# A change to a kernel

A Trainium2 kernel in raw Bass. Each change is traced through the code before it is run; then its result is given, and at the end why.

## The inputs

From the reference program:

~~~python
D_MODEL = 1024
BATCH = 1
SEQ = 512
DEPTH = 2
CHUNK = 64
Q_BLOCK = 128
A_WIDTH = D_MODEL // 2
CONV_WIDTH = 31
B_WIDTH = D_MODEL // 2
LRU_BLOCKS = 8
LRU_BLOCK_DIM = B_WIDTH // LRU_BLOCKS
LRU_CONV_WIDTH = 4
LRU_C = 8.0
IN_WIDTH = 2 * A_WIDTH + 2 * B_WIDTH
DIFF_HEADS = D_MODEL // 128
DIFF_HEAD_DIM = 64
DIFF_V_DIM = 2 * DIFF_HEAD_DIM
QK_WIDTH = DIFF_HEADS * 2 * DIFF_HEAD_DIM
V_WIDTH = DIFF_HEADS * DIFF_V_DIM
ROPE_THETA = 10000.0
D_FF = ((8 * D_MODEL // 3 + 255) // 256) * 256
LN_EPS = 1e-5
DN_ALPHA = (2 * DEPTH) ** 0.25
DN_BETA = (8 * DEPTH) ** -0.25
N_EVEN = (DEPTH + 1) // 2
N_ODD = DEPTH // 2
NEG_INF = -1e30
HEAD_DIM = 64
H_SB = 4
H_FOX = 4
H_MLA = 4
H_DIL = 4
N_HEADS_OUT = H_SB + H_FOX + H_MLA + H_DIL
D_MIX = N_HEADS_OUT * HEAD_DIM
MLA_Q_LORA = 256
MLA_KV_LORA = 128
MLA_NOPE = 64
MLA_ROPE = 32
MLA_V = HEAD_DIM
DIL_BRANCHES = ((128, 1), (512, 4), (2048, 16))
N_BR = len(DIL_BRANCHES)
N_SB = 3 * H_SB * HEAD_DIM
N_GROUPS = 4
TOP_K = 2
def setup_inputs(seed=0):
    out = dict(first_inputs(seed))
    for name, value in second_inputs(seed + 1).items():
        if name != "x":
            out[name + "_2"] = value
    return out
def setup_inputs(seed=0):
    import zlib
    import numpy as np
    out = dict(_drawn_inputs(seed))
    spreads = {}
    factors = {'even_b_in': 3.58,
     'even_conv_b': 4.077,
     'even_cnorm_g': 5.371,
     'even_cnorm_b': 6.999,
     'even_lru_conv_b': 3.647,
     'even_b_a': 42.303,
     'even_b_x': 33.098,
     'odd_subln_g': 5.683,
     'b_forget_2': 8.0,
     'g_cq_2': 8.0,
     'g_ckv_2': 5.064,
     'g_head_2': 3.994,
     'b_group_2': 23.966,
     'b_expert_2': 8.0}
    for name, (base, spread) in spreads.items():
        noise = np.random.default_rng([zlib.crc32(name.encode()), seed]).standard_normal(out[name].shape)
        drawn = base * np.exp(spread * noise) if base else spread * noise
        out[name] = __import__('jax').numpy.asarray(drawn.astype(out[name].dtype))
    for name, factor in factors.items():
        out[name] = (out[name] * factor).astype(out[name].dtype)
    return out
~~~

## The kernel

This version passes the check below. Parts that the changes do not touch are left out, as marked.

~~~python
from contextlib import ExitStack, contextmanager
import numpy as np
# ... lines 3 to 8 stand in the diff
AX = mybir.AxisListType
P = 128
T = 512
D = 1024
DT = D // P
QB = T // P
DEPTH = 2
FF = 2816
FT = FF // P
AT = 4
CONV = 31
LCONV = 4
HEADS1 = 8
ALPHA = (2 * DEPTH) ** 0.25
# ... lines 23 to 26 left out
EXPERTS = 16
# ... lines 28 to 34 stand in the diff
DIL_K, SB_K, FOX_K = 12, 18, 20
DIL_V, SB_V, FOX_V = 22, 28, 30
# ... lines 37 to 43 stand in the diff
C_ID, C_ONE, C_HALF, C_ROT, C_ROTM = 0, 128, 256, 384, 512
# ... lines 45 to 51 left out
def columns(table):
    at, out = 0, {}
# ... lines 54 to 59 left out
class Counts:
    def __init__(self, eng):
        self.eng, self.n, self.turns = eng, {}, []
    def of(self, event, scale=1, more=0):
        total = self.n.get(event, 0) * scale + more
        for reg, per in self.turns:
            if per.get(event):
                total = reg * (per[event] * scale) + total
        return total
    def add(self, event, k=1):
        self.n[event] = self.n.get(event, 0) + k
    @contextmanager
    def loop(self, turns, per):
        before = dict(self.n)
        with self.eng.Fori(0, turns) as i:
            self.turns.append((i, per))
            yield i
            self.turns.pop()
        for event in self.n:
            assert self.n[event] - before.get(event, 0) in (0, per.get(event, 0)), (event, self.n, before, per)
        self.n = {e: before.get(e, 0) + turns * per.get(e, 0) for e in {**self.n, **per}}
def steps_of(kind):
    plan = []
    for qb in range(QB):
        if kind == "dil":
            lo = max(qb - 1, 0)
# ... lines 86 to 90 left out
        else:
            rows = {"sb": 64, "fox": 66, "mla": 96}[kind]
# ... lines 93 to 99 left out
def t_turns(kind):
    values = 3 if kind == "dil" else 1
    return 2 * (values + sum(-(-len(blocks_of(kind, s)) // 4) for s in steps_of(kind)))
PAIR = {"steps": 2 * QB}
STAGED = {"dil": 9, "diff": 3, "sb": 3, "fox": 7, "mla": 4}
def build(nc, a, out):
    es = ExitStack()
    with es:
        def sb(name, *shape, dt=F32):
            return es.enter_context(nc.sbuf_tensor("sb_" + name, list(shape), dt))
# ... lines 110 to 132 stand in the diff
        rec = shared[:, :, :].rearrange("p a t -> p (a t)")[:, 0:AT * 520].rearrange("p (j t) -> p j t", t=520)
# ... lines 134 to 137 left out
        ps = es.enter_context(nc.psum_tensor("ps", [P, 8, T], F32))
# ... lines 139 to 144 stand in the diff
        layer_in = sem("layer_in")
        gates_in = sem("gates_in")
        sg_ready = sem("sg_ready")
        norm_sum = sem("norm_sum")
        norm_dev = sem("norm_dev")
        norm_sq = sem("norm_sq")
        norm_var = sem("norm_var")
        norm_inv = sem("norm_inv")
        norm_rstd = sem("norm_rstd")
        norm_out = sem("norm_out")
        rot_full = [sem(f"rot_full{b}") for b in range(2)]
        rot_free = [sem(f"rot_free{b}") for b in range(2)]
        staged = [sem(f"staged{b}") for b in range(2)]
        scored = sem("scored")
        kept = sem("kept")
        max_ready = sem("max_ready")
        exp_done = sem("exp_done")
        p_ready = sem("p_ready")
        o_full = sem("o_full")
        o_free = sem("o_free")
        t_full = sem("t_full")
        t_free = sem("t_free")
        fox_rows = sem("fox_rows")
        kept_gate = sem("kept_gate")
        route_in = sem("route_in")
        route_exp = sem("route_exp")
        spread_in = sem("spread_in")
        spread_full = [sem(f"spread_full{b}") for b in range(2)]
        spread_free = [sem(f"spread_free{b}") for b in range(2)]
        out_done = sem("out_done")
        ENGINES = 3
        def settle(e):
            e.sem_inc(settled, 1)
        def phase_wait(e, c):
# ... lines 179 to 184 stand in the diff
            phase_wait(e, c)
# ... lines 186 to 213 stand in the diff
                    m = e.matmul(ps[:, 4, :], avg, data(j), start=j == 0, stop=j == n - 1)
# ... lines 215 to 225 left out
        def norm_dve(e, c, data, n, width, eps, centred=False, each=False, scaled=None):
# ... lines 227 to 232 left out
            for g in range(n if each else 1):
# ... lines 234 to 243 left out
                for j in [g] if each else range(n):
                    if scaled:
                        e.scalar_tensor_tensor(data(j), data(j), scaled(j), row, ALU.mult, ALU.mult)
                    else:
                        e.tensor_tensor(data(j), data(j), row, ALU.mult).then_inc(norm_out, 1)
        def norm_act(e, c, data, n, centred=False, each=False, final=None):
# ... lines 250 to 264 left out
        def x_tile(j):
            return x[:, j, :]
        def o_tile(j):
            return o[:, j, :]
        def affine(params, gain, shift):
            def final(e, j, src):
                e.activation(x[:, j, :], src(j), ACT.Identity, bias=params[:, shift + j:shift + j + 1],
                             scale=params[:, gain + j:gain + j + 1])
# ... lines 273 to 443 left out
        def attend_dve(e, c, kind, pairs, o_first):
# ... lines 445 to 450 left out
            with c.loop(pairs, per_turn(kind)) as i:
                for what, t in order(kind):
# ... lines 453 to 471 left out
                    elif what == "head":
# ... lines 473 to 479 left out
                        for s, seg in enumerate(segs):
                            col = 4 + s if kind == "dil" else s
# ... lines 482 to 518 left out
        def route_dve(e, c):
# ... lines 520 to 554 left out
            e.tensor_tensor(route[:, :, RW:RW + 1], route[:, :, RMAX + 1:RMAX + 2], route[:, :, RMAX:RMAX + 1],
                            ALU.subtract).then_inc(route_in, 1)
# ... lines 557 to 600 left out
        def spread_pe(e, c):
            for k in range(EXPERTS):
                e.wait_ge(spread_in, c.of("spread", 2, k + 1))
                e.wait_ge(spread_free[k % 2], c.of("spread", 1, k // 2 + 1))
# ... lines 605 to 609 left out
        def spread_act(e, c):
            for k in range(EXPERTS):
                e.wait_ge(spread_full[k % 2], c.of("spread", 1, k // 2 + 1))
                e.copy(big[:, GATE + k, :], ps[:, 1 + k % 2, :]).then_inc(spread_free[k % 2], 1)
            c.add("spread", EXPERTS // 2)
        block = es.enter_context(nc.Block())
# ... lines 616 to 622 stand in the diff
        def _(e):
            c = Counts(e)
            def load(dst, src, s):
# ... lines 626 to 632 stand in the diff
            load(masks[:, :], a["masks"], const_in)
# ... lines 634 to 646 left out
            with c.loop(LAYERS2, LAYER) as l:
# ... lines 648 to 660 left out
                e.wait_ge(fox_rows, c.of("fox", 8 * 16, 8 * 16))
# ... lines 662 to 668 left out
                load_tiles(e, c, 2, lambda i, b: a["w_out2"][l, i * RING + b], DT * P)
# ... lines 670 to 682 stand in the diff
            phase_wait(e, c)
            load(out, x[:, :, :], out_done)
            e.wait_ge(out_done, 16)
        @block.tensor
# ... lines 687 to 706 stand in the diff
                for g in range(2):
                    m = e.matmul(ps[:, 4 * g + j, :], gates_w[:, AT * g + j, :], big[:, 12 + j, :], start=True, stop=True)
                m.then_inc(sg_ready, 1)
# ... lines 710 to 720 stand in the diff
            attend_pe(e, c, "diff", HEADS1 // 2)
# ... lines 722 to 728 stand in the diff
            with c.loop(LAYERS2, LAYER) as l:
# ... lines 730 to 736 stand in the diff
# ... lines 737 to 739 left out
# ... lines 740 to 747 stand in the diff
# ... lines 748 to 751 left out
# ... lines 752 to 783 stand in the diff
                ln(o_tile)
        @block.scalar
        def _(e):
            c = Counts(e)
            e.sem_inc(exp_done, SETS)
            def ln(data, params, gain, shift):
                f = affine(params, gain, shift)
                norm_act(e, c, data, DT, centred=True, final=lambda e, j: f(e, j, data))
# ... lines 792 to 810 stand in the diff
            e.activation(small[:, 8:12], p1[:, COL1["lam"]:COL1["lam"] + AT], ACT.Abs)
            e.drain()
# ... lines 813 to 825 stand in the diff
            for j in range(AT):
# ... lines 827 to 835 left out
            norm_act(e, c, lambda j: big[:, 8 + j, :], AT, centred=True,
# ... lines 837 to 848 stand in the diff
            attend_act(e, c, "diff", HEADS1 // 2)
# ... lines 850 to 871 stand in the diff
# ... lines 872 to 881 left out
                e.activation(g, g, ACT.Ln, bias=1.0).then_inc(kept_gate, 1)
# ... lines 883 to 886 left out
# ... lines 887 to 892 stand in the diff
                attend_act(e, c, "fox", 2)
                attend_act(e, c, "sb", 2)
# ... lines 895 to 915 stand in the diff
        def _(e):
            c = Counts(e)
            def ln(data):
                norm_dve(e, c, data, DT, D, LN_EPS, centred=True)
# ... lines 920 to 950 stand in the diff
            def taps(src, width, weights, bias, dst):
                for j in range(AT):
                    e.tensor_scalar(dst(j), src(j, 0), col(weights, j), col(bias, j), ALU.mult, ALU.add)
                for k in range(1, width):
                    e.drain()
                    for j in range(AT):
                        e.scalar_tensor_tensor(dst(j), src(j, k), col(weights, AT * k + j), dst(j), ALU.mult, ALU.add)
# ... lines 958 to 972 stand in the diff
# ... lines 973 to 1000 left out
            for j in range(AT):
                e.tensor_tensor_scan(root[:, j, :], h[:, j, :], gi[:, j, :], 0.0, ALU.mult, ALU.add)
# ... lines 1003 to 1013 stand in the diff
            attend_dve(e, c, "diff", HEADS1 // 2, 0)
# ... lines 1015 to 1035 stand in the diff
                phase(e, c)
# ... lines 1037 to 1043 left out
                e.wait_ge(kept_gate, c.of("fox", 1, 1))
# ... lines 1045 to 1049 left out
                e.memset(big[64:65, FOX_C, :], 1.0)
# ... lines 1051 to 1059 stand in the diff
                rope_dve(e, c, 2, cosm, sinm, lambda i, b: i * 2 + (MLA_Q + b))
# ... lines 1061 to 1065 left out
                phase(e, c)
# ... lines 1067 to 1093 stand in the diff
    r = np.zeros((P, P), np.float32)
    for start, width in rows:
        half = width // 2
# ... lines 1097 to 1100 left out
def constants():
# ... lines 1102 to 1127 left out
    tabs[ROPE0:ROPE1, 2, :], tabs[ROPE0:ROPE1, 3, :] = np.tile(cos, (2, 1)), np.tile(sin, (2, 1))
    return masks, consts, tabs
def by_tile(w, cols=P):
    *lead, k, n = w.shape
    m = len(lead)
# ... lines 1133 to 1138 stand in the diff
    return np.ascontiguousarray(np.concatenate(parts, axis=1))
def lay_out(i):
# ... lines 1141 to 1144 left out
    b_in = g["even_b_in"][0].reshape(16, P)[order].reshape(-1)
    gates = np.zeros((P, 2 * AT, P), np.float32)
# ... lines 1147 to 1158 left out
    at = {"sb": 0, "fox": 768, "f": 1536, "cq": 1540, "ckv": 1796, "kr": 1924, "dil": 1956}
# ... lines 1160 to 1176 left out
    return {
# ... lines 1178 to 1184 stand in the diff
    }
# ... lines 1186 to 1196 left out
~~~

## The check

Each version is built for the chip and then run in the instruction-level simulator with its race detector on. The run must end, and the outputs must be finite and agree with the reference within bounds. A version can fail by a data race, a semaphore race, a deadlock, NaN or inf, wrong values, a read of memory that it has not written, or a refusal by the build. The simulator fills memory that was never written with NaN and refuses most reads of bytes that still belong to an earlier tile. The race detector takes semaphore waits and drains, with what follows from them, as order. Queue order serves between TensorE's matmuls and transposes, except in the row-tile case below; on another engine it does not order a compute instruction's write after an earlier compute instruction's read, whatever the distance. It also counts as data races, when nothing orders them, two engines on one PSUM bank and 32-partition quadrant, reads included; two matmuls from different row tiles of one tiling mode into one bank and quadrant; and two Pool instructions in which different Q7 cores both read or both write the same 16 partitions, the cores being counted from each operand's start partition. A wait on an engine's compute instruction covers its earlier compute instructions. Most reads of SBUF or PSUM bytes last written under another tensor's name are refused, padding included.

## Change 1, to the kernel above

~~~diff
--- before.py
+++ after.py
@@ -3,6 +3,7 @@
 import concourse.bass as bass
 from concourse import mybir
 F32 = mybir.dt.float32
+F32R = mybir.dt.float32r
 U32 = mybir.dt.uint32
 ALU = mybir.AluOpType
 ACT = mybir.ActivationFunctionType
@@ -28,7 +29,7 @@
 GROUPS = 4
 ET = 4
 RING = 4
-SLOT = FT * P
+SLOT = FT * P // 2
 BIG = 34
 LAYERS2 = 2
 DIL_Q, SB_Q, FOX_Q, CQ = 0, 6, 8, 10
@@ -37,7 +38,7 @@
 CKV, MISC = 32, 33
 W_IN2_GROUPS = 9
 MLA_Q, MLA_KV, FOX_C = 0, 12, 22
-HID, GATE = 0, 4
+GATE = 0
 ROPE0, ROPE1 = 64, 96
 M_BAND, M_TRI, M_MOD4, M_MOD16, M_CHUNK, M_STRICT, M_KEEP = 0, 128, 256, 768, 1280, 1408, 1536
 M_COLS = 1664
@@ -110,23 +111,39 @@
         def sem(name):
             return es.enter_context(nc.semaphore(name))
         x = sb("x", P, DT, T)
-        o = sb("o", P, DT, T)
-        big = sb("big", P, BIG, T)
-        shared = sb("shared", P, 10, T)
         ring = sb("ring", P, RING, SLOT)
+        w_hi = sb("w_hi", P, 2, SLOT, dt=F32R)
+        w_lo = sb("w_lo", P, 2, SLOT, dt=F32R)
         tabs = sb("tabs", P, 4, T)
         masks = sb("masks", P, M_COLS)
         consts = sb("consts", P, C_COLS)
         p1 = sb("p1", P, NP1)
         p2 = sb("p2", P, NP2)
-        probs = sb("probs", P, 2, 1280)
-        probs_t = sb("probs_t", P, 10, P)
-        scan = sb("scan", P, T)
-        vtok = sb("vtok", P, 1024)
         stat = sb("stat", P, 2, 16)
         small = sb("small", P, 40)
         route = sb("route", P, QB, 96)
         picks = sb("picks", P, QB, 8, dt=U32)
+        arena = es.enter_context(nc.sbuf_tensor("arena", [P, 2560 + 1280 + 512 + 1024 + (BIG + 10 + DT) * T], F32))
+        base = nc.sbuf_base - 4 * arena.shape[1]
+        def at(name, offset, *shape, dt=F32):
+            return nc.alloc_sbuf_tensor_at("at_" + name, list(shape), dt, offset=base + 4 * offset)
+        probs = at("probs", 0, P, 2, 1280)
+        probs_t = at("probs_t", 2560, P, 10, P)
+        scan = at("scan", 3840, P, T)
+        vtok = at("vtok", 4352, P, 1024)
+        big_at = 5376
+        big = at("big", big_at, P, BIG, T)
+        shared_at = big_at + BIG * T
+        shared = at("shared", shared_at, P, 10, T)
+        o_at = shared_at + 10 * T
+        o = at("o", o_at, P, DT, T)
+        h_hi = at("h_hi", 0, P, FT, T, dt=F32R)
+        h_lo = at("h_lo", FT * T, P, FT, T, dt=F32R)
+        h_raw = shared[:, 0:2, :]
+        high = (at("high_hi", shared_at + 2 * T, P, DT, T, dt=F32R), at("high_lo", o_at, P, DT, T, dt=F32R))
+        low = (at("low_hi", big_at + 16 * T, P, DT, T, dt=F32R), at("low_lo", big_at + 24 * T, P, DT, T, dt=F32R))
+        eh_hi = at("eh_hi", shared_at + 2 * T, P, ET, T, dt=F32R)
+        eh_lo = at("eh_lo", shared_at + 6 * T, P, ET, T, dt=F32R)
         sq = shared
         st_q, st_k, st_v = shared[:, 0:3, :], shared[:, 3:6, :], shared[:, 6:9, :]
         u_buf = o[:, :, :].rearrange("p a t -> p (a t)")[:, 0:AT * 544].rearrange("p (j t) -> p j t", t=544)
@@ -139,6 +156,11 @@
         w_full = [sem(f"w_full{b}") for b in range(RING)]
         tile_done = [sem(f"tile_done{b}") for b in range(RING)]
         bank_free = [sem(f"bank_free{b}") for b in range(RING)]
+        hi_done = [sem(f"hi_done{b}") for b in range(RING)]
+        slot_split = [sem(f"slot_split{b}") for b in range(RING)]
+        act_hi = sem("act_hi")
+        act_split = sem("act_split")
+        hid_done = sem("hid_done")
         phase_done = sem("phase_done")
         const_in = sem("const_in")
         settled = sem("settled")
@@ -179,6 +201,7 @@
             e.wait_ge(phase_done, c.of("phase", ENGINES))
             settle(e)
         def phase(e, c):
+            settle(e)
             e.drain()
             e.sem_inc(phase_done, 1)
             c.add("phase")
@@ -186,28 +209,118 @@
         def load_tiles(e, c, groups, srcs, width):
             with c.loop(groups, {"group": 1}) as i:
                 for b in range(RING):
-                    e.wait_ge(tile_done[b], c.of("group", 1, 1))
+                    e.wait_ge(slot_split[b], c.of("group", 1, 1))
                     src = srcs(i, b)
                     e.dma_start(ring[:, b, 0:width], src).then_inc(w_full[b], 16)
                 c.add("group")
-        def mul_tiles(e, c, groups, kt, rhs, rows=P):
+        def split_act(e, c, width, b, ahead):
+            e.wait_ge(w_full[b], c.of("group", 16, 16 + 16 * ahead))
+            e.activation(w_hi[:, b % 2, 0:width], ring[:, b, 0:width], ACT.Copy).then_inc(hi_done[b], 1)
+        def split_dve(e, c, width, b, ahead):
+            e.wait_ge(hi_done[b], c.of("group", 1, 1 + ahead))
+            e.tensor_tensor(w_lo[:, b % 2, 0:width], ring[:, b, 0:width], w_hi[:, b % 2, 0:width].bitcast(F32),
+                            ALU.subtract).then_inc(slot_split[b], 1)
+        def take_tiles(e, c, groups, split, width, take, start=True, end=True, loop=True):
+            def group(i, last):
+                for b in range(RING):
+                    e.wait_ge(tile_done[b], c.of("group", 1, 2))
+                    m = take(i, b)
+                    if m is not None:
+                        m.then_inc(bank_free[b], 1)
+                    if b < 2 or not last:
+                        split(e, c, width, (b + 2) % RING, b // 2)
+                c.add("group")
+            if start:
+                for b in range(2):
+                    split(e, c, width, b, 0)
+            turns = groups - 1 if end else groups
+            if turns > 1 and loop:
+                with c.loop(turns, {"group": 1}) as i:
+                    group(i, False)
+            else:
+                for i in range(turns):
+                    group(i, False)
+            if end:
+                group(groups - 1, True)
+        def hidden_tiles(e, c, split, take):
+            for b in range(2):
+                split(e, c, DT * P, b, 0)
+            def group(i, last):
+                for b in range(RING):
+                    e.wait_ge(tile_done[b], c.of("group", 1, 2))
+                    m = take(i, b)
+                    if m is not None:
+                        m.then_inc(bank_free[b], 1)
+                    if b < 2 or not last:
+                        split(e, c, DT * P, (b + 2) % RING, b // 2)
+                c.add("group")
+            with c.loop(FT // 2 - 1, {"group": 1, "hidden": 2}) as i:
+                group(i, False)
+            group(FT // 2 - 1, True)
+        def expert_tiles(e, c, split, take):
+            def group(k, g, last):
+                width = DT * P if g < 2 else ET * P
+                ahead = DT * P if g in (0, 3) else ET * P
+                for b in range(RING):
+                    e.wait_ge(tile_done[b], c.of("group", 1, 2))
+                    m = take(k, g, b)
+                    if m is not None:
+                        m.then_inc(bank_free[b], 1)
+                    if b < 2:
+                        split(e, c, width, b + 2, 0)
+                    elif not last:
+                        split(e, c, ahead, b - 2, 1)
+                c.add("group")
+            for b in range(2):
+                split(e, c, DT * P, b, 0)
+            with c.loop(EXPERTS - 1, {"group": 4, "hidden": ET}) as k:
+                for g in range(4):
+                    group(k, g, False)
+            for g in range(4):
+                group(EXPERTS - 1, g, g == 3)
+        def mul3(e, out_, k, cols, b, rhs_hi, rhs_lo, start, stop):
+            hi, lo = w_hi[:, b % 2, k * cols:(k + 1) * cols], w_lo[:, b % 2, k * cols:(k + 1) * cols]
+            e.matmul(out_, hi, rhs_hi, start=start, stop=False)
+            e.matmul(out_, hi, rhs_lo, start=False, stop=False)
+            return e.matmul(out_, lo, rhs_hi, start=False, stop=stop)
+        def mul_tiles(e, c, groups, halves):
             with c.loop(groups, {"group": 1}) as i:
                 for b in range(RING):
-                    e.wait_ge(w_full[b], c.of("group", 16, 16))
+                    e.wait_ge(slot_split[b], c.of("group", 1, 2))
                     e.wait_ge(bank_free[b], c.of("group", 1, 1))
-                    for k in range(kt):
-                        m = e.matmul(ps[0:rows, b, :], ring[:, b, k * rows:(k + 1) * rows], rhs(k),
-                                     start=k == 0, stop=k == kt - 1)
+                    for k in range(DT):
+                        m = mul3(e, ps[:, b, :], k, P, b, halves[0][:, k, :], halves[1][:, k, :], k == 0, k == DT - 1)
                     m.then_inc(tile_done[b], 1)
                 c.add("group")
-        def take_tiles(e, c, groups, take):
-            with c.loop(groups, {"group": 1}) as i:
-                for b in range(RING):
-                    e.wait_ge(tile_done[b], c.of("group", 1, 2))
-                    take(i, b).then_inc(bank_free[b], 1)
-                c.add("group")
-        def skip_tiles(c, groups):
-            c.add("group", groups)
+        def halve_act(e, c, halves, src):
+            for j in range(DT):
+                e.activation(halves[0][:, j, :], src(j), ACT.Copy).then_inc(act_hi, 1)
+        def halve_dve(e, c, halves, src):
+            for j in range(DT):
+                e.wait_ge(act_hi, c.of("halves", 1, j + 1))
+                e.tensor_tensor(halves[1][:, j, :], src(j), halves[0][:, j, :].bitcast(F32), ALU.subtract)\
+                    .then_inc(act_split, 1)
+            c.add("halves", DT)
+        def halve_pe(e, c):
+            e.wait_ge(act_split, c.of("halves", 1, DT))
+            settle(e)
+            c.add("halves", DT)
+        def silu_act(e, c, b, j):
+            e.wait_ge(hid_done, c.of("hidden", 1, 1))
+            c.add("hidden")
+            return e.activation(h_raw[:, j % 2, :], ps[:, b, :], ACT.Silu)
+        def hidden_dve(e, c, b, j, hi, lo, gate=None):
+            e.wait_ge(bank_free[b - 1], c.of("group", 1, 2))
+            c.add("hidden")
+            h = h_raw[:, j % 2, :]
+            e.tensor_tensor(h, h, ps[:, b, :], ALU.mult).then_inc(bank_free[b], 1)
+            e.drain()
+            if gate is not None:
+                e.tensor_tensor(h, h, gate, ALU.mult)
+                e.drain()
+            e.tensor_copy(hi, h)
+            e.drain()
+            e.tensor_tensor(lo, h, hi.bitcast(F32), ALU.subtract).then_inc(hid_done, 1)
         def norm_pe(e, c, data, n, avg, centred=False, each=False):
             if centred:
                 for j in range(n):
@@ -616,7 +729,7 @@
         LAYER = {"group": W_IN2_GROUPS + 2 + 2 + 4 * EXPERTS, "phase": 14, "layer": 1, "rope": 6 + 3, "steps": 2 * 8 * 4,
                  "routes": 1, "spread": EXPERTS // 2, "norm_sum": 2, "norm_dev": 2 * DT, "norm_out": 2 * DT,
                  "norm_sq": 3 * DT + 3, "norm_inv": 4 + DT, "norm_var": 4 + DT, "norm_rstd": 4 + DT, "fox": 1,
-                 "kept": 16, "turns": 2 * sum(t_turns(k) for k in ("dil", "mla", "fox", "sb")),
+                 "halves": 3 * DT, "hidden": EXPERTS * ET, "kept": 16, "turns": 2 * sum(t_turns(k) for k in ("dil", "mla", "fox", "sb")),
                  "st0": 2 * sum(STAGED[k] for k in ("dil", "mla", "fox", "sb")),
                  "st1": 2 * sum(STAGED[k] for k in ("dil", "mla", "fox", "sb"))}
         @block.sync
@@ -626,7 +739,7 @@
                 e.dma_start(dst, src).then_inc(s, 16)
             def feed_forward(layer):
                 load_tiles(e, c, FT // 2, lambda i, b: a["w_up" if b % 2 else "w_gate"][layer, i * 2 + b // 2], DT * P)
-                load_tiles(e, c, 2, lambda i, b: a["w_down"][layer, i * RING + b], FT * P)
+                load_tiles(e, c, 4, lambda i, b: a["w_down"][layer, i * RING + b], SLOT)
             load(x[:, :, :], a["x"], const_in)
             load(p1[:, :], a["p1"], const_in)
             load(consts[:, :], a["consts"], const_in)
@@ -670,13 +783,13 @@
                 with c.loop(EXPERTS, {"group": 4}) as k:
                     for half in range(2):
                         for b in range(RING):
-                            e.wait_ge(tile_done[b], c.of("group", 1, 1))
+                            e.wait_ge(slot_split[b], c.of("group", 1, 1))
                             e.dma_start(ring[:, b, 0:DT * P], a["w3" if b % 2 else "w1"][l, k, 2 * half + b // 2])\
                                 .then_inc(w_full[b], 16)
                         c.add("group")
                     for half in range(2):
                         for b in range(RING):
-                            e.wait_ge(tile_done[b], c.of("group", 1, 1))
+                            e.wait_ge(slot_split[b], c.of("group", 1, 1))
                             e.dma_start(ring[:, b, 0:ET * P], a["w2"][l, k, RING * half + b]).then_inc(w_full[b], 16)
                         c.add("group")
                 c.add("phase", 8)
@@ -687,20 +800,34 @@
         def _(e):
             c = Counts(e)
             e.sem_inc(scored, LEAD)
-            for s in (*tile_done, *bank_free, *rot_free, *spread_free, t_free, o_free):
+            for s in (*tile_done, *slot_split, *bank_free, *rot_free, *spread_free, t_free, o_free):
                 e.sem_inc(s, 1)
+            e.sem_inc(hid_done, 2)
             e.sem_inc(o_full, SETS)
             def ln(data):
                 norm_pe(e, c, data, DT, ones, centred=True)
                 phase(e, c)
             def feed_forward():
-                mul_tiles(e, c, FT // 2, DT, x_tile)
-                phase(e, c)
-                mul_tiles(e, c, 2, FT, lambda k: big[:, k, :])
+                halve_pe(e, c)
+                mul_tiles(e, c, FT // 2, high)
+                c.add("hidden", FT)
+                phase(e, c)
+                with c.loop(4, {"group": 1}) as i:
+                    for b in range(RING):
+                        e.wait_ge(slot_split[b], c.of("group", 1, 2))
+                        if b % 2 == 0:
+                            e.wait_ge(bank_free[b + 1], c.of("group", 1, 1))
+                        for k in range(FT // 2):
+                            kt = b % 2 * (FT // 2) + k
+                            m = mul3(e, ps[:, b - b % 2, :], k, P, b, h_hi[:, kt, :], h_lo[:, kt, :],
+                                     kt == 0, kt == FT - 1)
+                        m.then_inc(tile_done[b], 1)
+                    c.add("group")
                 phase(e, c)
                 ln(x_tile)
             e.wait_ge(const_in, 6 * 16)
-            mul_tiles(e, c, 4, DT, x_tile)
+            halve_pe(e, c)
+            mul_tiles(e, c, 4, low)
             phase(e, c)
             phase(e, c)
             for j in range(AT):
@@ -710,11 +837,13 @@
             phase(e, c)
             norm_pe(e, c, lambda j: big[:, 8 + j, :], AT, ones, centred=True)
             phase(e, c)
-            mul_tiles(e, c, 2, DT, lambda k: big[:, 8 + k, :])
+            halve_pe(e, c)
+            mul_tiles(e, c, 2, low)
             phase(e, c)
             ln(x_tile)
             feed_forward()
-            mul_tiles(e, c, 6, DT, x_tile)
+            halve_pe(e, c)
+            mul_tiles(e, c, 6, high)
             phase(e, c)
             rope_pe(e, c, HEADS1, consts[:, C_ROT:C_ROT + P], lambda i, b: i * 2 + b)
             phase(e, c)
@@ -722,7 +851,8 @@
             phase(e, c)
             norm_pe(e, c, o_tile, HEADS1, ones, each=True)
             phase(e, c)
-            mul_tiles(e, c, 2, DT, o_tile)
+            halve_pe(e, c)
+            mul_tiles(e, c, 2, low)
             phase(e, c)
             ln(x_tile)
             feed_forward()
@@ -730,7 +860,8 @@
                 e.wait_ge(layer_in, c.of("layer", 16, 16))
                 settle(e)
                 c.add("layer")
-                mul_tiles(e, c, W_IN2_GROUPS, DT, x_tile)
+                halve_pe(e, c)
+                mul_tiles(e, c, W_IN2_GROUPS, high)
                 phase(e, c)
                 for first in (DIL_Q, DIL_K):
                     rope_pe(e, c, 3, consts[:, C_ROT:C_ROT + P], lambda i, b: i * 2 + (first + b))
@@ -740,8 +871,15 @@
                 norm_pe(e, c, lambda j: big[:, CQ + j, :], 2, ones)
                 norm_pe(e, c, lambda j: big[:, CKV + j, :], 1, ones)
                 phase(e, c)
-                mul_tiles(e, c, 1, 2, lambda k: big[:, CQ + k, :], rows=ROPE1)
-                mul_tiles(e, c, 1, 1, lambda k: big[:, CKV + k, :])
+                for kt, first, rows in ((2, CQ, ROPE1), (1, CKV, P)):
+                    for b in range(RING):
+                        e.wait_ge(w_full[b], c.of("group", 16, 16))
+                        e.wait_ge(bank_free[b], c.of("group", 1, 1))
+                        for k in range(kt):
+                            m = e.matmul(ps[0:rows, b, :], ring[:, b, k * rows:(k + 1) * rows], big[:, first + k, :],
+                                         start=k == 0, stop=k == kt - 1)
+                        m.then_inc(tile_done[b], 1)
+                    c.add("group")
                 phase(e, c)
                 rope_pe(e, c, 2, consts[:, C_ROTM:C_ROTM + P], lambda i, b: i * 2 + (MLA_Q + b))
                 rope_pe(e, c, 1, consts[:, C_ROTM:C_ROTM + P], lambda i, b: MISC if b == 0 else MLA_Q + 4)
@@ -752,32 +890,34 @@
                 phase(e, c)
                 norm_pe(e, c, o_tile, DT, half1, each=True)
                 phase(e, c)
-                mul_tiles(e, c, 2, DT, o_tile)
+                halve_pe(e, c)
+                mul_tiles(e, c, 2, low)
                 phase(e, c)
                 ln(x_tile)
                 route_pe(e)
                 phase(e, c)
                 spread_pe(e, c)
                 phase(e, c)
-                with c.loop(EXPERTS, {"group": 4}) as k:
+                halve_pe(e, c)
+                with c.loop(EXPERTS, {"group": 4, "hidden": ET}) as k:
                     for half in range(2):
                         for b in range(RING):
-                            e.wait_ge(w_full[b], c.of("group", 16, 16))
+                            e.wait_ge(slot_split[b], c.of("group", 1, 2))
                             e.wait_ge(bank_free[b], c.of("group", 1, 1))
                             for kt in range(DT):
-                                m = e.matmul(ps[:, b, :], ring[:, b, kt * P:(kt + 1) * P], x[:, kt, :],
-                                             start=kt == 0, stop=kt == DT - 1)
+                                m = mul3(e, ps[:, b, :], kt, P, b, low[0][:, kt, :], low[1][:, kt, :],
+                                         kt == 0, kt == DT - 1)
                             m.then_inc(tile_done[b], 1)
                         c.add("group")
-                    for b in (1, 3):
-                        e.wait_ge(bank_free[b], c.of("group", 1, 1))
+                    e.wait_ge(hid_done, c.of("hidden", 1, 2 + ET))
+                    c.add("hidden", ET)
                     for half in range(2):
                         for b in range(RING):
-                            e.wait_ge(w_full[b], c.of("group", 16, 16))
+                            e.wait_ge(slot_split[b], c.of("group", 1, 2))
                             e.wait_ge(bank_free[b], c.of("group", 1, 1))
                             for kt in range(ET):
-                                m = e.matmul(ps[:, b, :], ring[:, b, kt * P:(kt + 1) * P], big[:, HID + kt, :],
-                                             start=kt == 0, stop=kt == ET - 1)
+                                m = mul3(e, ps[:, b, :], kt, P, b, eh_hi[:, kt, :], eh_lo[:, kt, :],
+                                         kt == 0, kt == ET - 1)
                             m.then_inc(tile_done[b], 1)
                         c.add("group")
                 phase(e, c)
@@ -792,19 +932,28 @@
                 phase(e, c)
             def col(name, j=0):
                 return p1[:, COL1[name] + j:COL1[name] + j + 1]
-            def take(turns, dst, scale=1.0, banks=(0, 2), func=ACT.Copy):
-                with c.loop(turns, {"group": 1}) as i:
-                    for b in banks:
-                        e.wait_ge(tile_done[b], c.of("group", 1, 2))
-                        e.activation(dst(i, b), ps[:, b, :], func, scale=scale).then_inc(bank_free[b], 1)
-                    c.add("group")
+            def copies(dst, scale=1.0):
+                def take(i, b):
+                    if b % 2 == 0:
+                        return e.activation(dst(i, b), ps[:, b, :], ACT.Copy, scale=scale)
+                return take
+            def nothing(i, b):
+                return None
             def take_one(b, dst, scale=1.0):
                 e.wait_ge(tile_done[b], c.of("group", 1, 2))
                 e.activation(dst, ps[0:dst.shape[0], b, :], ACT.Copy, scale=scale).then_inc(bank_free[b], 1)
+            def out_product(src):
+                halve_act(e, c, low, src)
+                take_tiles(e, c, 2, split_act, DT * P, nothing)
+                phase(e, c)
             def feed_forward(layer):
-                take(FT // 2, lambda i, b: big[:, i * 2 + b // 2, :], func=ACT.Silu)
-                phase(e, c)
-                c.add("group", 2)
+                halve_act(e, c, high, x_tile)
+                def take(i, b):
+                    if b % 2 == 0:
+                        return silu_act(e, c, b, b // 2)
+                hidden_tiles(e, c, split_act, take)
+                phase(e, c)
+                take_tiles(e, c, 4, split_act, SLOT, nothing)
                 phase(e, c)
                 ln(x_tile, p1, COL1[f"fg{layer}"], COL1[f"fb{layer}"])
             e.wait_ge(const_in, 6 * 16)
@@ -813,13 +962,13 @@
             e.activation(small[:, 12:16], small[:, 8:12], ACT.Exp, scale=-1.0)
             e.drain()
             e.activation(small[:, 16:20], small[:, 12:16], ACT.Ln, bias=1.0)
-            for j in range(AT):
-                e.wait_ge(tile_done[0], c.of("group", 1, 2))
-                e.activation(big[:, j, :], ps[:, 0, :], ACT.Sigmoid, bias=col("b_in", 4 * j)).then_inc(bank_free[0], 1)
-                e.wait_ge(tile_done[2], c.of("group", 1, 2))
-                e.activation(big[:, 4 + j, :], ps[:, 2, :], ACT.Gelu_apprx_tanh, bias=col("b_in", 4 * j + 2))\
-                    .then_inc(bank_free[2], 1)
-                c.add("group")
+            halve_act(e, c, low, x_tile)
+            def gates(j, b):
+                if b == 0:
+                    return e.activation(big[:, j, :], ps[:, 0, :], ACT.Sigmoid, bias=col("b_in", 4 * j))
+                if b == 2:
+                    return e.activation(big[:, 4 + j, :], ps[:, 2, :], ACT.Gelu_apprx_tanh, bias=col("b_in", 4 * j + 2))
+            take_tiles(e, c, 4, split_act, DT * P, gates, loop=False)
             phase(e, c)
             phase(e, c)
             e.activation(small[:, 20:22], small[:, 2:4], ACT.Exp)
@@ -837,12 +986,12 @@
                      final=lambda e, j: e.activation(big[:, 8 + j, :], big[:, 8 + j, :], ACT.Silu, bias=col("cn_b", j),
                                                      scale=col("cn_g", j)))
             phase(e, c)
-            c.add("group", 2)
-            phase(e, c)
+            out_product(lambda j: big[:, 8 + j, :])
             ln(x_tile, p1, COL1["mg0"], COL1["mb0"])
             feed_forward(0)
-            take(2, lambda i, b: big[:, i * RING + b, :], 0.125)
-            take(4, lambda i, b: big[:, i * RING + (8 + b), :])
+            halve_act(e, c, high, x_tile)
+            take_tiles(e, c, 2, split_act, DT * P, copies(lambda i, b: big[:, i * RING + b, :], 0.125), end=False)
+            take_tiles(e, c, 4, split_act, DT * P, copies(lambda i, b: big[:, i * RING + (8 + b), :]), start=False)
             phase(e, c)
             c.add("rope", HEADS1)
             phase(e, c)
@@ -850,22 +999,22 @@
             phase(e, c)
             norm_act(e, c, o_tile, HEADS1, each=True)
             phase(e, c)
-            c.add("group", 2)
-            phase(e, c)
+            out_product(o_tile)
             ln(x_tile, p1, COL1["mg1"], COL1["mb1"])
             feed_forward(1)
             with c.loop(LAYERS2, LAYER) as l:
                 e.wait_ge(layer_in, c.of("layer", 16, 16))
                 settle(e)
                 c.add("layer")
-                take(2, lambda i, b: big[:, i * RING + b, :], 0.125)
-                take_one(0, big[:, FOX_Q, :], 0.125)
-                take_one(2, big[:, CQ, :])
-                c.add("group")
-                take(5, lambda i, b: big[:, i * RING + (DIL_K + b), :])
-                take_one(0, big[:, CKV, :])
-                take_one(2, o[:, 0, :])
-                c.add("group")
+                halve_act(e, c, high, x_tile)
+                w = DT * P
+                take_tiles(e, c, 2, split_act, w, copies(lambda i, b: big[:, i * RING + b, :], 0.125), end=False)
+                take_tiles(e, c, 1, split_act, w, lambda i, b: copies(
+                    lambda i, b: big[:, FOX_Q + b, :], 1.0 if b == 2 else 0.125)(i, b), start=False, end=False)
+                take_tiles(e, c, 5, split_act, w, copies(lambda i, b: big[:, i * RING + (DIL_K + b), :]),
+                           start=False, end=False)
+                take_tiles(e, c, 1, split_act, w, copies(lambda i, b: big[:, CKV, :] if b == 0 else probs[:, 0, 0:T]),
+                           start=False)
                 phase(e, c)
                 phase(e, c)
                 attend_act(e, c, "dil", 2)
@@ -887,6 +1036,8 @@
                 for b in (0, 2):
                     take_one(b, big[:, MLA_KV + b, :])
                 c.add("group")
+                for b in range(RING):
+                    e.sem_inc(hi_done[b], 2)
                 phase(e, c)
                 phase(e, c)
                 attend_act(e, c, "mla", 2)
@@ -895,21 +1046,17 @@
                 phase(e, c)
                 norm_act(e, c, o_tile, DT, each=True)
                 phase(e, c)
-                c.add("group", 2)
-                phase(e, c)
+                out_product(o_tile)
                 ln(x_tile, p2, COL2["ln1_g"], COL2["ln1_b"])
                 phase(e, c)
                 route_act(e, c)
                 spread_act(e, c)
                 phase(e, c)
-                with c.loop(EXPERTS, {"group": 4}) as k:
-                    for half in range(2):
-                        for b in (0, 2):
-                            e.wait_ge(tile_done[b], c.of("group", 1, 2))
-                            e.activation(big[:, HID + 2 * half + b // 2, :], ps[:, b, :], ACT.Silu)\
-                                .then_inc(bank_free[b], 1)
-                        c.add("group")
-                    c.add("group", 2)
+                halve_act(e, c, low, x_tile)
+                def take(k, g, b):
+                    if g < 2 and b % 2 == 0:
+                        return silu_act(e, c, b, b // 2)
+                expert_tiles(e, c, split_act, take)
                 phase(e, c)
                 ln(o_tile, p2, COL2["ln2_g"], COL2["ln2_b"])
         @block.vector
@@ -920,31 +1067,34 @@
                 phase(e, c)
             def col(name, j=0):
                 return p1[:, COL1[name] + j:COL1[name] + j + 1]
-            def add_to_x():
-                with c.loop(2, {"group": 1}) as i:
-                    for b in range(RING):
-                        e.wait_ge(tile_done[b], c.of("group", 1, 2))
-                        e.scalar_tensor_tensor(x[:, i * RING + b, :], x[:, i * RING + b, :], ALPHA, ps[:, b, :],
-                                               ALU.mult, ALU.add).then_inc(bank_free[b], 1)
-                    c.add("group")
+            def out_product(src):
+                def take(i, b):
+                    xt = x[:, i * RING + b, :]
+                    return e.scalar_tensor_tensor(xt, xt, ALPHA, ps[:, b, :], ALU.mult, ALU.add)
+                halve_dve(e, c, low, src)
+                take_tiles(e, c, 2, split_dve, DT * P, take)
                 phase(e, c)
             def feed_forward():
-                with c.loop(FT // 2, {"group": 1}) as i:
-                    for b in (1, 3):
-                        e.wait_ge(tile_done[b], c.of("group", 1, 2))
-                        e.wait_ge(bank_free[b - 1], c.of("group", 1, 2))
-                        h = big[:, i * 2 + b // 2, :]
-                        e.tensor_tensor(h, h, ps[:, b, :], ALU.mult).then_inc(bank_free[b], 1)
-                    c.add("group")
-                phase(e, c)
-                add_to_x()
+                def hidden(i, b):
+                    if b % 2:
+                        j = i * 2 + b // 2
+                        hidden_dve(e, c, b, b // 2, h_hi[:, j, :], h_lo[:, j, :])
+                def take(i, b):
+                    if b % 2:
+                        xt = x[:, i * 2 + b // 2, :]
+                        e.sem_inc(bank_free[b - 1], 1)
+                        return e.scalar_tensor_tensor(xt, xt, ALPHA, ps[:, b - 1, :], ALU.mult, ALU.add)
+                halve_dve(e, c, high, x_tile)
+                hidden_tiles(e, c, split_dve, hidden)
+                phase(e, c)
+                take_tiles(e, c, 4, split_dve, SLOT, take)
+                phase(e, c)
                 ln(x_tile)
-            def take(turns, dst, scale=1.0):
-                with c.loop(turns, {"group": 1}) as i:
-                    for b in (1, 3):
-                        e.wait_ge(tile_done[b], c.of("group", 1, 2))
-                        e.tensor_scalar(dst(i, b), ps[:, b, :], scale, None, ALU.mult).then_inc(bank_free[b], 1)
-                    c.add("group")
+            def copies(dst, scale=1.0):
+                def take(i, b):
+                    if b % 2:
+                        return e.tensor_scalar(dst(i, b), ps[:, b, :], scale, None, ALU.mult)
+                return take
             def take_one(b, dst, scale=1.0):
                 e.wait_ge(tile_done[b], c.of("group", 1, 2))
                 e.tensor_scalar(dst, ps[:, b, :], scale, None, ALU.mult).then_inc(bank_free[b], 1)
@@ -958,15 +1108,16 @@
             e.wait_ge(const_in, 6 * 16)
             e.memset(u_buf[:, :, 0:CONV - 1], 0.0)
             e.memset(rec[:, :, 0:LCONV - 1], 0.0)
-            for j in range(AT):
-                e.wait_ge(tile_done[1], c.of("group", 1, 2))
-                e.wait_ge(bank_free[0], c.of("group", 1, 2))
-                e.scalar_tensor_tensor(u_buf[:, j, CONV - 1:CONV - 1 + T], ps[:, 1, :], col("b_in", 4 * j + 1),
-                                       big[:, j, :], ALU.add, ALU.mult).then_inc(bank_free[1], 1)
-                e.wait_ge(tile_done[3], c.of("group", 1, 2))
-                e.tensor_scalar(rec[:, j, LCONV - 1:LCONV - 1 + T], ps[:, 3, :], col("b_in", 4 * j + 3), None, ALU.add)\
-                    .then_inc(bank_free[3], 1)
-                c.add("group")
+            halve_dve(e, c, low, x_tile)
+            def mixer_in(j, b):
+                if b == 1:
+                    e.wait_ge(bank_free[0], c.of("group", 1, 2))
+                    return e.scalar_tensor_tensor(u_buf[:, j, CONV - 1:CONV - 1 + T], ps[:, 1, :],
+                                                  col("b_in", 4 * j + 1), big[:, j, :], ALU.add, ALU.mult)
+                if b == 3:
+                    return e.tensor_scalar(rec[:, j, LCONV - 1:LCONV - 1 + T], ps[:, 3, :], col("b_in", 4 * j + 3),
+                                           None, ALU.add)
+            take_tiles(e, c, 4, split_dve, DT * P, mixer_in, loop=False)
             phase(e, c)
             taps(lambda j, k: rec[:, j, k:k + T], LCONV, "lconv_w", "lconv_b", lambda j: big[:, 12 + j, :])
             e.tensor_scalar(small[:, 24:28], p1[:, COL1["lam"]:COL1["lam"] + AT], -1.0, 0.0, ALU.mult, ALU.max)
@@ -1003,11 +1154,12 @@
             e.drain()
             e.tensor_tensor(big[:, 12:16, :], root, big[:, 4:8, :], ALU.mult)
             phase(e, c)
-            add_to_x()
+            out_product(lambda j: big[:, 8 + j, :])
             ln(x_tile)
             feed_forward()
-            take(2, lambda i, b: big[:, i * RING + b, :], 0.125)
-            take(4, lambda i, b: big[:, i * RING + (8 + b), :])
+            halve_dve(e, c, high, x_tile)
+            take_tiles(e, c, 2, split_dve, DT * P, copies(lambda i, b: big[:, i * RING + b, :], 0.125), end=False)
+            take_tiles(e, c, 4, split_dve, DT * P, copies(lambda i, b: big[:, i * RING + (8 + b), :]), start=False)
             phase(e, c)
             rope_dve(e, c, HEADS1, tabs[:, 0, :], tabs[:, 1, :], lambda i, b: i * 2 + b)
             phase(e, c)
@@ -1015,21 +1167,22 @@
             phase(e, c)
             norm_dve(e, c, o_tile, HEADS1, P, LN_EPS, each=True, scaled=lambda j: small[:, 5:6])
             phase(e, c)
-            add_to_x()
+            out_product(o_tile)
             ln(x_tile)
             feed_forward()
             with c.loop(LAYERS2, LAYER) as l:
                 e.wait_ge(layer_in, c.of("layer", 16, 16))
                 settle(e)
                 c.add("layer")
-                take(2, lambda i, b: big[:, i * RING + b, :], 0.125)
-                take_one(1, big[:, FOX_Q + 1, :], 0.125)
-                take_one(3, big[:, CQ + 1, :])
-                c.add("group")
-                take(5, lambda i, b: big[:, i * RING + (DIL_K + b), :])
-                take_one(1, big[:, MISC, :])
-                take_one(3, o[:, 1, :])
-                c.add("group")
+                halve_dve(e, c, high, x_tile)
+                w = DT * P
+                take_tiles(e, c, 2, split_dve, w, copies(lambda i, b: big[:, i * RING + b, :], 0.125), end=False)
+                take_tiles(e, c, 1, split_dve, w, lambda i, b: copies(
+                    lambda i, b: big[:, FOX_Q + b, :], 1.0 if b == 3 else 0.125)(i, b), start=False, end=False)
+                take_tiles(e, c, 5, split_dve, w, copies(lambda i, b: big[:, i * RING + (DIL_K + b), :]),
+                           start=False, end=False)
+                take_tiles(e, c, 1, split_dve, w, copies(lambda i, b: big[:, MISC, :] if b == 1 else probs[:, 1, 0:T]),
+                           start=False)
                 phase(e, c)
                 for first in (DIL_Q, DIL_K):
                     rope_dve(e, c, 3, tabs[:, 0, :], tabs[:, 1, :], lambda i, b: i * 2 + (first + b))
@@ -1051,9 +1204,16 @@
                 e.drain()
                 e.tensor_scalar(g[:, T:2 * T], f[:, T:2 * T], -1.0, None, ALU.mult)
                 phase(e, c)
+                for b in range(RING):
+                    e.wait_ge(tile_done[b], c.of("group", 1, 2))
+                    e.sem_inc(slot_split[b], 1)
                 c.add("group")
-                for b in (1, 3):
-                    take_one(b, big[:, MLA_KV + b, :])
+                for b in range(RING):
+                    if b % 2:
+                        take_one(b, big[:, MLA_KV + b, :])
+                    else:
+                        e.wait_ge(tile_done[b], c.of("group", 1, 2))
+                    e.sem_inc(slot_split[b], 1)
                 c.add("group")
                 phase(e, c)
                 cosm, sinm = tabs[:, 2, :], tabs[:, 3, :]
@@ -1067,27 +1227,20 @@
                 norm_dve(e, c, o_tile, DT, 64, RMS_EPS, each=True,
                          scaled=lambda j: p2[:, COL2["g_head"] + j:COL2["g_head"] + j + 1])
                 phase(e, c)
-                add_to_x()
+                out_product(o_tile)
                 ln(x_tile)
                 phase(e, c)
                 route_dve(e, c)
                 phase(e, c)
-                with c.loop(EXPERTS, {"group": 4}) as k:
-                    for half in range(2):
-                        for b in (1, 3):
-                            e.wait_ge(tile_done[b], c.of("group", 1, 2))
-                            e.wait_ge(bank_free[b - 1], c.of("group", 1, 2))
-                            h = big[:, HID + 2 * half + b // 2, :]
-                            e.tensor_tensor(h, h, big[:, k + GATE, :], ALU.mult)
-                            e.drain()
-                            e.tensor_tensor(h, h, ps[:, b, :], ALU.mult).then_inc(bank_free[b], 1)
-                        c.add("group")
-                    for half in range(2):
-                        for b in range(RING):
-                            e.wait_ge(tile_done[b], c.of("group", 1, 2))
-                            y = o[:, RING * half + b, :]
-                            e.tensor_tensor(y, y, ps[:, b, :], ALU.add).then_inc(bank_free[b], 1)
-                        c.add("group")
+                halve_dve(e, c, low, x_tile)
+                def take(k, g, b):
+                    if g >= 2:
+                        y = o[:, RING * (g - 2) + b, :]
+                        return e.tensor_tensor(y, y, ps[:, b, :], ALU.add)
+                    if b % 2:
+                        j = 2 * g + b // 2
+                        hidden_dve(e, c, b, b // 2, eh_hi[:, j, :], eh_lo[:, j, :], big[:, k + GATE, :])
+                expert_tiles(e, c, split_dve, take)
                 phase(e, c)
                 ln(o_tile)
 def rotation(rows):
@@ -1133,6 +1286,10 @@
     w = w.reshape(*lead, k // P, P, n // cols, cols)
     w = np.transpose(w, (*range(m), m + 2, m + 1, m, m + 3))
     return np.ascontiguousarray(w).reshape(*lead, n // cols, P, (k // P) * cols)
+def by_half(w):
+    *lead, tiles, p, n = w.shape
+    w = np.moveaxis(w.reshape(*lead, tiles, p, 2, n // 2), -2, -3)
+    return np.ascontiguousarray(w).reshape(*lead, 2 * tiles, p, n // 2)
 def by_column(v):
     return v.reshape(-1, P).T
 def pack(parts):
@@ -1178,7 +1335,7 @@
         "x": np.ascontiguousarray(g["x"][0].T.reshape(DT, P, T).transpose(1, 0, 2)),
         "p1": p1, "p2": p2, "consts": consts, "masks": masks, "tabs": tabs, "gates": gates,
         "w_in": np.ascontiguousarray(w_in), "w_out": by_tile(g["even_w_out"][0]),
-        "w_gate": by_tile(g["ffn_w_gate"]), "w_up": by_tile(g["ffn_w_up"]), "w_down": by_tile(g["ffn_w_down"]),
+        "w_gate": by_tile(g["ffn_w_gate"]), "w_up": by_tile(g["ffn_w_up"]), "w_down": by_half(by_tile(g["ffn_w_down"])),
         "w_qkv": by_tile(g["odd_w_qkv"][0]), "w_out1": by_tile(g["odd_w_out"][0]),
         "w_in2": by_tile(w_in2), "w_uq": by_tile(g["w_uq_2"], ROPE1), "w_ukv": by_tile(g["w_ukv_2"]),
         "w_out2": by_tile(g["w_out_2"]), "w1": by_tile(g["w1_2"]), "w3": by_tile(g["w3_2"]), "w2": by_tile(g["w2_2"]),
~~~

### Trace

1. Hunks in order.
- F32R; SLOT 2816→1408; HID removed, GATE 4→0.
- `w_hi`, `w_lo` added; `arena` with views placed at offsets (probs … o, h_hi/h_lo, high, low, eh).
- Semaphores hi_done, slot_split, act_hi, act_split, hid_done.
- `phase` gains `settle`; the loader waits slot_split.
- New split, halve, mul3, take and hidden helpers; LAYER gains halves and hidden.
- Sync: `w_down` in 4 groups of half tiles. PE, Act and DVE are rewired; MLA stays fp32. Host: `by_half`.

2. Does it fit? Removed: ring 4·2816 = 11264 words, probs 2560, probs_t 1280, scan 512, vtok 1024, o+big+shared 52·512 = 26624; sum 43264. Added: ring 5632, w_hi and w_lo 2816 each, arena 5376+26624 = 32000; sum 43264. The total is unchanged, so the space that served before serves again. 128000 bytes is a multiple of 128, so `base = nc.sbuf_base - 4 * arena.shape[1]` gains no padding.

3. Overlaps of the views, in words. big 5376..22784, shared ..27904, o ..32000. h_hi 0..11264 and h_lo ..22528 end inside big. h_raw is shared[0:2], 22784..23808; high_hi 23808..27904; high_lo is o. So hidden writing never meets high or h_raw. low is big tiles 16..31; eh is shared 2..9. Gates are big 0..15, clear of low; o accumulates clear of eh. No live pair overlaps in the printed uses.

4. Is anything read under an old name? W_IN2 keeps high_lo in o, so tiles 34 and 35 move from o to `probs[:, 0, 0:T]` and `probs[:, 1, 0:T]`, by Act and DVE. The input mixer writes u_buf (o) and rec (shared) with low in big, so the memset pads survive. The out projections read big 8..15 or o and write big 16..31. MoE adds into o, which low and eh leave alone. Where gates_w lies, and whether attention relies on a one-time fill of probs or vtok, are left-out lines; no printed line shows such a read.

5. Ring trips. slot_split starts at 1 from PE. Group 0: Sync passes ≥1, w_full reaches 16, Act splits (≥16), hi_done 1, DVE splits, slot_split 2, PE passes ≥2. Sync loads group 1 at ≥2, so the DVE read is over, and the Act read too since DVE waited hi_done. Group g repeats this with g+1 and g+2. In the last group, `if b < 2 or not last` drops the splits of a next group. Counts stay one per slot and group.

6. w_hi/w_lo have two buffers for four slots. Slot b+2 goes to buffer b%2 only after `e.wait_ge(tile_done[b], c.of("group", 1, 2))` on both Act and DVE, so PE has finished reading. PE had waited slot_split[b], which covers DVE's read of w_hi before Act overwrites it. The queue-order gap for same-engine WAW is thereby covered by semaphores. At a new stage's start, buffers 0 and 1 were last used by slots 2 and 3, whose tile_done was also waited.

7. Deadlock in a group? Act b=0: take, split 2; b=1: split 3; b=2: take, split next 0. DVE follows with the same slots. PE tile 2 needs slot_split[2], which needs only tile_done[0] and a load. In experts, PE's wait for hid_done comes after g=1; DVE reaches the fourth hidden on tiles PE has already issued. No cycle.

8. hid_done starts at 2. Hidden n waits n+1, thus n-1 DVE completions, which includes hidden n-2, the last user of h_raw[n%2]. PE waits hidden+2+4 before w2: all four of the expert. eh for k+1 is rewritten after DVE has waited all tile_done of group 3. The drains inside `hidden_dve` order its own reads and writes. Counts: 10·2+2 = 22 = FT; MoE 15·4+4 = 64 = LAYER's hidden; halves 3·8.

9. bank_free, one per bank and group? Hidden: Act gives even banks, `hidden_dve` odd, returning None so no second increment. w_down: DVE at odd b does `e.sem_inc(bank_free[b - 1], 1)` before its read of bank b-1. Could PE overwrite too early? PE's w_down waits only `bank_free[b + 1]`, attached to the reading instruction; the early even count is next waited after a phase with drain. Closed. Act touches no bank there, so only PE and DVE meet on one.

10. w_down arithmetic: SLOT = 11·128. Tile 4i+b of `by_half` is half b%2 of output 2i+b//2; kt = b%2·11+k, start at kt 0, stop at 21; x index 2i+b//2. All agree. Both halves accumulate in one bank with a single clearing matmul, the form that the Trainium skill's page on PSUM gives for an accumulation chain.

11. MLA bypasses splitting. PE waits w_full and reads ring. DVE waits all four tile_done in each of two groups, then increments slot_split once per slot, so reload follows the reads. Act adds 2 to each hi_done. Then hi_done equals the group count, so out_product's wait g+1 needs a real split. These increments of slot_split and hi_done are separated from those of the splits by phases.

12. W_IN2: 2+1+5+1 = 9 groups. Group 2 maps FOX_Q+b: 8, 9 scaled 0.125, 10, 11 scaled 1. Group 8: CKV, MISC, two dumps. Expert widths: ahead is DT·P for g 0 and 3, ET·P for 1 and 2, matching the next group's load. Phase counts stay: each removed phase reappears in out_product or feed_forward.

13. Operands: both sides of mul3 are F32R, written as F32R by Act or DVE; subtractions read `bitcast(F32)` of the same tensor. PSUM output is fp32, one bank. DVE instructions have at most one PSUM input. hi·hi+hi·lo+lo·hi drops only lo·lo, negligible. Whether `alloc_sbuf_tensor_at` accepts overlaps is the builder's matter; nothing printed contradicts it.

14. Weighing: no fault found. The riskiest new access is Act's overwrite of w_hi[b%2] two tiles later, closed by the tile_done wait in `group`. Residual risk lies in aliased names within left-out attention and routing lines, and in the placement call. The forecast is a pass.

Verdict before the run: it passes the check (chance of passing: 75 in 100).

### Result

The version passed the check.

## Why change 1 passed

A near version read memory that it had not written, or went out of bounds:

~~~text
RuntimeError: Attempt to read data for sbuf tensor at_big_53 (id: 24) accessed memory that's potentially conflicting with
  - at_low_hi_60 (line 129, 
~~~

From that version to this one:

~~~diff
--- before.py
+++ after.py
@@ -39,5 +39,5 @@
 W_IN2_GROUPS = 9
 MLA_Q, MLA_KV, FOX_C = 0, 12, 22
-HID, GATE = 0, 4
+GATE = 0
 ROPE0, ROPE1 = 64, 96
 M_BAND, M_TRI, M_MOD4, M_MOD16, M_CHUNK, M_STRICT, M_KEEP = 0, 128, 256, 768, 1280, 1408, 1536
~~~

The tight place is the reuse of `big` in the expert phase. `low_hi` sits at `big_at + 16 * T` with DT = 8 tiles, so it covers big tiles 16 to 23. `spread_act` writes the 16 gates to `big[:, GATE + k, :]`, then `halve_act(e, c, low, x_tile)` fills `low_hi`, and `hidden_dve` later reads `big[:, k + GATE, :]`. With `GATE = 0` the gates take tiles 0 to 15 and end exactly where `low_hi` starts.

The near version differs only in `HID, GATE = 0, 4`. There the gates take tiles 4 to 19, so experts 12 to 15 share tiles 16 to 19 with `low_hi`. The high halves overwrite those gates, and the next read goes through `at_big` to bytes last written as `at_low_hi`. The message names those two tensors; it does not name the instruction, so the first bad read is likely the gate operand at k = 12.

The older kernel also had `GATE` at 4, but no `low` view lay in `big`; its hidden tiles used 0 to 3. The deciding rule, that most reads of bytes last written under another tensor's name are refused, comes from the stated check and shows in the message. Run on a chip, not run, the near version would multiply by overwritten gates.

The trace in hindsight. The forecast was right. Step 3 decided it with "Gates are big 0..15, clear of low", the boundary the near version crosses, though step 14 ranked the reuse of `w_hi` as riskier.

One step is false. Step 7: slot_split[2] "needs only tile_done[0] and a load". In the hidden stages Act's split of slot 2 also queues behind `silu_act`, which waits on `hid_done`, and DVE's split waits on `hi_done[2]`. PE tile 2 needs `bank_free[2]` too. The `hid_done` wait asks only for hidden n-2, so no cycle follows.

Step 4 rested on left-out lines for `gates_w` and attention; step 13 left the placement call to the builder. The pass settles both for the simulator.

To carry over. When a change lays new views over an existing buffer, list the tile range of every index constant still used on that buffer, and check each range that stays live against the new views.
